# A change to a kernel

A Trainium2 kernel in raw Bass. Each change is traced through the code before it is run; then its result is given, and at the end why.

## The inputs

From the reference program:

~~~python
D_MODEL = 2048
BATCH = 1
SEQ = 256
DEPTH = 1
CHUNK = 64
H_A = 8
DK_A = 128
DV_A = 128
D_A = H_A * DK_A
H_B = 8
DH_B = 128
D_B = H_B * DH_B
N_PAST_CHUNKS = 8
BAND = N_PAST_CHUNKS + 1
REL_FUTURE = CHUNK - 1
REL_PAST = 2 * CHUNK - 1
N_REL = REL_FUTURE + REL_PAST + 1
D_FF = -(-8 * D_MODEL // (3 * 256)) * 256
N_IN = 4 * D_A + 3 * D_B + 2 * D_MODEL
EPS = 1e-6
HEAD_DIM = 128
MIX_WIDTH = D_MODEL
NSA_HEADS = MIX_WIDTH // 2 // HEAD_DIM
NSA_KV_GROUPS = 2
NSA_HPG = NSA_HEADS // NSA_KV_GROUPS
MOBA_HEADS = MIX_WIDTH // 2 // HEAD_DIM
CMP_LEN = 32
CMP_STRIDE = 16
CMP_HIDDEN = HEAD_DIM
SEL_LEN = 64
SEL_TOPK = 16
WINDOW = 512
MOBA_BLOCK = 256
MOBA_TOPK = 3
D_FF_2 = 4 * D_MODEL
ROPE_THETA = 10000.0
NSA_Q_CHUNK = 64
MOBA_Q_CHUNK = 16
NSA_Q_W = NSA_HEADS * HEAD_DIM
NSA_KV_W = NSA_KV_GROUPS * HEAD_DIM
NSA_GATE_W = 3 * NSA_HEADS
MOBA_W = MOBA_HEADS * HEAD_DIM
IN_WIDTHS = (NSA_Q_W,) + (NSA_KV_W,) * 6 + (NSA_GATE_W, MOBA_W, MOBA_W, MOBA_W)
def setup_inputs(seed=0):
    out = dict(first_inputs(seed))
    for name, value in second_inputs(seed + 1).items():
        if name != "x":
            out[name + "_2"] = value
    return out
def setup_inputs(seed=0):
    import zlib
    import numpy as np
    out = dict(_drawn_inputs(seed))
    spreads = {}
    factors = {'b_gate': 8.0,
     'norm_mix': 5.456,
     'norm_ffn': 15.317,
     'hgrn_lb_logits': 2.867,
     'hgrn_out_gain': 7.875,
     'q_gain': 8.0,
     'k_gain': 8.0,
     'rel_bias': 22.733,
     'b_ada_2': 12.529,
     'pre_norm_mix_2': 47.143,
     'post_norm_mix_2': 200.0,
     'cmp_k_pos_2': 64.0,
     'cmp_v_pos_2': 165.602,
     'pre_norm_ffn_2': 200.0,
     'post_norm_ffn_2': 200.0,
     'cmp_k_w1_2': 4.017,
     'cmp_k_w2_2': 4.114,
     'cmp_v_w1_2': 3.511,
     'cmp_v_w2_2': 2.873}
    for name, (base, spread) in spreads.items():
        noise = np.random.default_rng([zlib.crc32(name.encode()), seed]).standard_normal(out[name].shape)
        drawn = base * np.exp(spread * noise) if base else spread * noise
        out[name] = __import__('jax').numpy.asarray(drawn.astype(out[name].dtype))
    for name, factor in factors.items():
        out[name] = (out[name] * factor).astype(out[name].dtype)
    return out
~~~

## The kernel

This version passes the check below. Parts that the changes do not touch are left out, as marked.

~~~python
from contextlib import ExitStack
import numpy as np
import concourse.bass as bass
from concourse import mybir
F32 = mybir.dt.float32
F32R = mybir.dt.float32r
U8 = mybir.dt.uint8
ACT = mybir.ActivationFunctionType
ALU = mybir.AluOpType
AX = mybir.AxisListType
ds = bass.ds
P = 128
T = 256
TT = T // P
D = 2048
KT = D // P
H = 8
# ... lines 18 to 27 left out
SCALE = float(P) ** -0.5
# ... lines 29 to 31 left out
KU = 2
GCOL = 512
# ... lines 34 to 36 left out
GT = GCOL // P
# ... lines 38 to 54 left out
N_PAIRED = 7
EXT = 384
# ... lines 57 to 126 left out
def build(nc, A, out, scratch):
    with ExitStack() as ctx:
# ... lines 129 to 131 left out
        def S(name):
            if name not in sems:
                sems[name] = ctx.enter_context(nc.semaphore(name))
            return sems[name]
# ... lines 136 to 144 left out
        arena = sb("arena", [P, 11 * BLK + BLK // 2])
# ... lines 146 to 161 left out
        acc = ctx.enter_context(nc.psum_tensor("acc", [P, 2, 2 * GCOL], F32))
        W = ctx.enter_context(nc.psum_tensor("W", [P, 4, 512], F32))
        Wf = W[:].rearrange("p a b -> p (a b)")
        def blk(i, n=1):
            return arena[:, i * BLK:int((i + n) * BLK)]
# ... lines 167 to 170 left out
        def V(name, n=1, at=0):
            return col[:, COLS[name] + at:COLS[name] + at + n]
# ... lines 173 to 188 left out
        mT = tiles(blk(0, 2))
# ... lines 190 to 194 left out
        TH = H * P
# ... lines 196 to 213 left out
        def tokens(ap):
            return ap.rearrange("p (t n) -> p t n", t=TT)
# ... lines 216 to 219 left out
        def bank(x, i, j):
            return x[32 * i:32 * i + 32, j * 256:(j + 1) * 256]
        def cols(ap, c):
            return ap[:, :, c * GCOL:(c + 1) * GCOL]
        X = tokens(blk(2, 2))
        gtmp = blk(4, 0.5)
        gt2 = tokens(gtmp)
        act32 = blk(5)
        junk = blk(6).rearrange("p (c t n) -> p c t n", c=2, t=TT)
        O = tokens(blk(0, 2))
        OB = tokens(blk(8, 2))
        rowB = blk(7)
        h32 = tiles(blk(4, 2))
        turned = Wf[:, 0:2 * GCOL]
        UP = [acc[:, (PHASES["ffn2"][1] + h) % 2] for h in range(2)]
        DOWN = [Wf[:, 0:2 * GCOL], Wf[:, 2 * GCOL:], UP[0], UP[1]]
# ... lines 236 to 241 stand in the diff
        vwin = arena[:, 2560:3072].rearrange("p (t n) -> p t n", t=TT)
        cx = blk(9)
        cxp = [y[:].rearrange("p a b -> p (a b)")[:, 0:60 * CMP_LEN].rearrange("p (l e c) -> p l e c", e=2, c=30)
               for y in (yH, yL)]
        hidP = W[0:60, 3, 0:256].rearrange("p (k n) -> p k n", k=2)
        hidS = W[:, 3, 256:316].rearrange("p (k c) -> p k c", k=2)
# ... lines 248 to 255 left out
        roped = [tokens(b[:, 0:1024]) for b in turns]
        swung = [tokens(b[:, 1024:2048]) for b in turns]
# ... lines 258 to 310 left out
        def _(sp):
            pl = Place()
            def load(src, shape=None, split=True):
# ... lines 314 to 316 left out
                dst = raw[:, s].rearrange("p (k n) -> p k n", k=shape or KU)
                sp.dma_start(dst, src).then_inc(landed[s], 16)
                pl.u += 1
                if split and pl.follows():
                    m, k0 = (pl.a + pl.oa) * GT + pl.j // 2, pl.j % 2 * UW
# ... lines 322 to 325 left out
            def group(w, c0, units, k0=0):
                for u in range(units):
                    load(wv[w][:, k0 + u * KU:k0 + (u + 1) * KU, c0:c0 + GCOL])
# ... lines 329 to 334 left out
            sp.dma_start(col[:], A["cols"]).then_inc(S("cols_in"), 16)
            for u in range(8):
                src = A["xT"].rearrange("(k p) t -> p k t", p=P)[:, KU * u:KU * (u + 1)]
                sp.dma_start(x0[:, KU * u:KU * (u + 1)], src).then_inc(S(f"x_in{u}"), 16)
# ... lines 339 to 439 left out
            for t in range(TT):
                for c in range(4):
                    sp.wait_ge(S("x_done"), 4 * t + c + 1)
                    sp.dma_start(out[t * P:(t + 1) * P, c * GCOL:(c + 1) * GCOL], cols(X, c)[:, t]).then_inc(S("stored"), 16)
            sp.wait_ge(S("stored"), 128)
        @block.gpsimd
        def _(pool):
            def gate_bias(n):
                src = bass.AP(A["b_gate"].tensor, n * GCOL, [[0, P], [1, GCOL]])
                pool.dma_start(brow[n], src).then_inc(S(f"bias_in{n % 2}"), 16)
# ... lines 450 to 464 left out
            src = bass.AP(scratch.tensor, 0, [[1, P], [EXT, H], [1, T]])
            pool.dma_start(tiles(HK), src).then_inc(S("hk_in"), 16)
# ... lines 467 to 472 left out
            pool.dma_start(X, A["x"].rearrange("(t p) n -> p t n", p=P)).then_inc(S("x_again"), 16)
# ... lines 474 to 495 left out
        def _(act):
            pl = Place()
            def hi():
# ... lines 499 to 502 left out
                act.activation(whi[:, v], raw[:, s], ACT.Copy).then_inc(S("w_hi"), 1)
# ... lines 504 to 507 left out
            def group(units=8, hooks={}, begin=0):
                for u in range(begin, units):
                    hi()
                    if u in hooks:
                        hooks[u]()
                pl.g += 1
# ... lines 514 to 526 left out
            def root(k):
                act.wait_ge(S("nm_tot"), k)
                act.activation(rs[:, k], tot, ACT.Sqrt, bias=epsc, scale=1.0 / D).then_inc(S("nm_root"), 1)
            def norm_hi(k, c, h32):
                act.wait_ge(S("h_ready"), 4 * (k - 1) + c + 1)
                act.activation(hH[:, 4 * c:4 * c + 4], h32[:, 4 * c:4 * c + 4], ACT.Copy).then_inc(S("h_hi"), 1)
            def modulated(index, shift):
                for u in range(8):
                    if u in (4, 6):
                        hi()
                    for j in (2 * u, 2 * u + 1):
                        act.wait_ge(S("h_mod"), 16 * (index - 2) + j + 1)
# ... lines 539 to 550 left out
                def run():
                    act.wait_ge(S(f"x_rows{t}"), 16)
                    act.activation(blk(6 + t), xn0[:, t], ACT.Square, accum_out=tot[:, t:t + 1]).then_inc(S("x_sq"), 1)
                return run
            def first_root():
                act.wait_ge(S("tables_in"), 16)
                act.wait_ge(S("x_sq"), TT)
                act.activation(rs[:, 0], tot, ACT.Sqrt, bias=epsc, scale=1.0 / D).then_inc(S("nm_root"), 1)
# ... lines 559 to 561 left out
            def evac_sig(g, v, dst, sem):
                def run():
                    if g == 0:
                        act.wait_ge(S("rs0_in"), 1)
                    a = tokens(full(g, v))
                    for t in range(TT):
                        ins = act.activation(dst[:, t], a[:, t], ACT.Sigmoid, scale=rs[:, 0, t:t + 1])
                    ins.then_inc(S(sem), 1)
                return run
            def evac_copy(g, v, dst, sem, scaled=True):
                def run():
                    a = tokens(full(g, v))
                    if scaled:
                        for t in range(TT):
                            ins = act.activation(dst[:, t], a[:, t], ACT.Identity, scale=rs[:, 0, t:t + 1])
                    else:
                        ins = act.activation(dst, a, ACT.Copy)
                    ins.then_inc(S(sem), 1)
                return run
            def q_copy(i):
                def run():
                    act.wait_ge(S("fq_turn"), 2 + i + 1)
                    src = acc[:, i].rearrange("p (h t s) -> p t h s", h=GT, t=TT)
                    for t in range(TT):
                        ins = act.activation(by_tile(qa, t, slice(GT * i, GT * (i + 1))), src[:, t], ACT.Copy)
                    ins.then_inc(S("q_in"), 1)
# ... lines 588 to 592 left out
            def level_exp(l):
                def run():
                    act.wait_ge(S("c_diff"), l)
                    k, q = dec[:, 0:TH], dec[:, TH:2 * TH]
                    src = q if l < N_PAIRED else Cb[:, TH:2 * TH]
                    act.activation(k, k, ACT.Exp, scale=-1.0)
                    act.activation(q, src, ACT.Exp).then_inc(S("c_exp"), 1)
                return run
            def values_copy():
                act.wait_ge(S("i_mm"), 1)
                act.activation(iav[:, 1], Wf[:, 1024:2048], ACT.Copy).then_inc(S("i_in"), 1)
# ... lines 604 to 623 left out
            hv = lambda b, i: halfv(tokens(b), i)
# ... lines 625 to 640 left out
            def off_copy():
                act.wait_ge(S("lvl"), N_PAIRED + 1)
                act.activation(reversed_last(off.rearrange("p (h s) -> p h s", h=H)), Wf[:, 0:TH].rearrange("p (h s) -> p h s", h=H), ACT.Copy)\
                   .then_inc(S("off_in"), 1)
            def head_square(k):
                def run():
                    src = (ob, qb, kb)[k]
                    if k == 0:
                        act.wait_ge(S("o_mm"), 1)
                        act.wait_ge(S("ext_out"), 16)
                        act.activation(ob, Wf, ACT.Copy).then_inc(S("o_in"), 1)
                        act.wait_ge(S("o_in"), 1)
                    else:
                        act.wait_ge(S("hn_sum"), k)
                        act.wait_ge(S("qk_in"), 4)
                    act.activation(Cb, src, ACT.Square).then_inc(S("hn_sq"), 1)
                return run
            def head_root(k):
                def run():
                    act.wait_ge(S("hn_sum"), k + 1)
                    act.activation(rr[:, 0], rr[:, 2], ACT.Sqrt, bias=epsc, scale=1.0 / P).then_inc(S("hn_root"), 1)
                return run
            def ya_hi():
                act.wait_ge(S("hn_turn"), 1)
                for h in range(H):
                    ins = act.activation(yH[:, h], Wf[:, h * T:(h + 1) * T], ACT.Identity, scale=V("out_gain", 1, h))
                ins.then_inc(S("y_hi"), 1)
            def head_copy(k):
                def run():
                    x, g = ((qb, q_scale), (kb, V("k_gain")))[k - 1]
                    act.wait_ge(S("hn_turn"), k + 1)
                    act.activation(backward(x) if k == 1 else x.rearrange("p (j t) -> p j t", t=P),
                                   Wf.rearrange("p (j t) -> p j t", t=P), ACT.Identity, scale=g).then_inc(S("hn_done"), 1)
                return run
            def gate_sig(n, dst):
                def run():
                    act.wait_ge(S("gate_lin"), n + 1)
                    x = cols(dst, n % 4)
                    act.activation(x, x, ACT.Sigmoid).then_inc(S("gate_in"), 1)
# ... lines 680 to 686 left out
            def att(n, n0, n1):
                if n0 <= n - 3 < n1 and jobs[n - 3][7]:
                    kind, q, k, vs, y, head, fst, lst, gt = jobs[n - 3]
                    act.wait_ge(S("att_pv"), n - 3 + 1)
                    src = W[:, 3, (head % 2) * T:(head % 2 + 1) * T].rearrange("p (j t) -> p j t", t=P)
                    act.activation(backward(y) if kind == "bias" else y.rearrange("p (j t) -> p j t", t=P), src, ACT.Copy)\
                       .then_inc(S("att_y"), 1)
                    if n - 3 in pair_of:
# ... lines 695 to 700 left out
                        act.activation(pair_dst(p, (yH, yH, hH)), pair_src(p), ACT.Copy).then_inc(S("pair_hi"), 1)
                if n0 <= n - 2 < n1:
# ... lines 703 to 707 left out
                    act.activation(pt2[:, m % 2, 0:width], W[:, 2, 0:width], ACT.Copy).then_inc(S("att_pt"), 1)
                if n0 <= n < n1:
                    kind = jobs[n][0]
                    act.wait_ge(S("att_neg"), n + 1)
                    for t, (a, b) in enumerate(parts(kind)):
                        p = sb3[:, n % 3, a:b]
                        ins = act.activation(p, p, ACT.Exp, bias=stat[:, 1, n % 3, t:t + 1],
                                             scale=1.0 if kind == "bias" else SCALE,
# ... lines 716 to 729 left out
            def merged_hi(c):
                act.wait_ge(S("w_used"), PHASES["proj_b"][0])
                act.wait_ge(S("m_turn"), c + 1)
                act.activation(hH[:, 4 * c:4 * c + 4], tiles(turned), ACT.Copy).then_inc(S("m_hi"), 1)
# ... lines 734 to 749 left out
                hi()
            pl.g += 1
            def square_x1(c):
                def run():
                    act.wait_ge(S("x1"), c + 1)
                    token_square(1, c, X)
# ... lines 756 to 780 stand in the diff
            hi_x1(2)()
            hi()
            square_x1(3)()
            hi()
            evac_x1(3)()
            hi_x1(3)()
            root(1)
            G1 = PHASES["ffn1"][1]
            def ffn_sig(g, vpos):
                act.wait_ge(S("w_used"), vpos)
                a = tokens(acc[:, g % 2])
                for t in range(TT):
                    ins = act.activation(gt2[:, t], a[:, t], ACT.Sigmoid, scale=rs[:, 1, t:t + 1])
                ins.then_inc(S("ff_sig"), 1)
            def product_hi(q):
                act.activation(in_banks(yH[:, q]), by_bank(gated_turned), ACT.Copy).then_inc(S("ff_hi"), 1)
            def shift(i, n):
                for b in range(i, i + n):
                    ins = act.activation(bank(gated_turned, b % 4, b // 4), bank(banked, b // 4, b % 4), ACT.Copy)
                if i + n == 16:
                    ins.then_inc(S("ff_moved"), 1)
            def ffn1(begin, down, n):
                if down:
                    pl.phase("ffn1")
                    for u in range(12):
                        hi()
                        if u == 4:
                            act.wait_ge(S("ff_bank"), n)
# ... lines 809 to 817 left out
                if down:
                    act.wait_ge(S("ff_moved"), n)
                    act.wait_ge(S("w_used"), pl.v + pl.ov - 13)
                    product_hi(slice(0, GT))
# ... lines 822 to 832 left out
            act.wait_ge(S("ff_bank"), 11)
            shift(0, 16)
            act.wait_ge(S("ff_moved"), 11)
            product_hi(slice(GT, 2 * GT))
# ... lines 837 to 840 left out
            for c, ahead in enumerate((0, 2, 1, 1)):
# ... lines 842 to 844 left out
                token_square(2, c, X, TT if c < 3 else 1)
# ... lines 846 to 848 left out
            act.activation(wgh, wg, ACT.Copy).then_inc(S("wg_hi"), 1)
            def values(g, v, dst):
                def run():
                    act.wait_ge(S("w_used"), v)
                    act.activation(dst, tokens(acc[:, g % 2])[:, :, T:], ACT.Copy).then_inc(S("kv_in"), 1)
                return run
            def headed(e, g, dst, width=1024):
                def run():
                    act.wait_ge(S("rope_turn"), e + 1)
                    act.activation(dst, acc[:, g % 2, 0:width], ACT.Copy).then_inc(S("headed"), 1)
# ... lines 859 to 862 left out
            def row_copy(n):
                def run():
                    act.wait_ge(S("row_mm"), n + 1)
                    act.activation(rowT, W[0:KT, 2, 0:P], ACT.Copy).then_inc(S("row_sb"), 1)
                return run
            group(hooks={3: values(gg, v2 + 8, roped[0][:, :, T:]), 6: headed(0, gg, blk(0, 0.5)), 7: row_copy(0)})
            def x_hi(kind):
                def run():
                    act.wait_ge(S("cx"), kind + 1)
                    src = cx[:, kind * 1024:kind * 1024 + 960].rearrange("p (l c) -> p l c", c=30)
                    act.activation(cxp[kind][:, :, 0], src, ACT.Copy).then_inc(S("cx_hi"), 1)
                return run
            def also(*fs):
                return lambda: [f() for f in fs]
            group(hooks={5: x_hi(0), 6: also(headed(1, gg + 1, qn[:, 0:1024]), x_hi(1))})
# ... lines 878 to 880 left out
            def gates_rows():
                act.wait_ge(S("gates_mm"), 1)
                act.activation(gateT, W[0:2 * N_GATE, 2, 0:T], ACT.Copy).then_inc(S("gates_rows"), 1)
# ... lines 884 to 887 left out
            def kvc_copy():
                act.wait_ge(S("cmp_kv"), 1)
                act.activation(kcT.rearrange("p g c -> p (g c)"), W[:, 0, 0:2 * P], ACT.Copy)
                act.activation(vcm.rearrange("p g c -> p (g c)"), W[:, 0, 2 * P:4 * P], ACT.Copy)\
# ... lines 892 to 949 left out
                def run():
                    act.wait_ge(S("o_sum"), c + 1)
                    token_square(3, c, O)
# ... lines 953 to 987 left out
            def turned_hi(n, h, dst):
                act.wait_ge(S("f2_turn"), 2 * n - 1 + h)
                act.activation(dst[:, 4 * h:4 * h + 4], tiles(act_turned[h]), ACT.Copy).then_inc(S("f2_hi"), 1)
# ... lines 991 to 1063 left out
        def _(pe):
# ... lines 1065 to 1067 left out
            def group(units, xh, xl, free, k0=0, ready=None, mid=None, hooks={}, a=None, tile=None):
# ... lines 1069 to 1071 left out
                for u in range(units):
# ... lines 1073 to 1075 left out
                    def products(x, w, start, stop):
                        for k in range(KU):
# ... lines 1078 to 1080 left out
                            first = start and u == 0 and k == 0
# ... lines 1082 to 1100 left out
            def halved_group(units, xh, xl, free, ready=None, a=None):
# ... lines 1102 to 1104 left out
                for t in range(TT):
                    for u in range(units):
                        v = (pl.v + u) % NSPLIT
                        def products(x, w, start, stop):
                            for k in range(KU):
                                kt = u * KU + k
                                first = start and u == 0 and k == 0
# ... lines 1112 to 1127 left out
            def h_ready(index, part):
                def run(u):
                    if u % 2 == 0:
                        pe.wait_ge(S(part), 4 * (index - 1) + u // 2 + 1)
                return run
            def turn(src, ps, sem):
# ... lines 1134 to 1136 left out
                ins.then_inc(S(sem), 1)
            def row_turn(n, a):
                def run():
                    pe.wait_ge(S("row_cols"), n + 1)
                    pe.transpose(W[0:KT, 2, 0:P], modA[:, a], ident).then_inc(S("row_mm"), 1)
# ... lines 1142 to 1145 left out
            def modulated(index, k, rs_count, odd, summed, warm):
                def chunk(c):
                    def run():
                        pe.wait_ge(S(summed[0]), summed[1][c])
                        if c >= 2:
                            pe.wait_ge(S("h_mod"), 16 * (index - 2) + 4 * (c - 2) + 4)
                        turn(cols(X, c), odd if c % 2 else turned, "h_turn")
# ... lines 1153 to 1164 left out
            def mod_ready(index):
                def run(u):
                    pe.wait_ge(S("h_mod_lo"), 8 * (index - 2) + u + 1)
                return run
            def mod_tile(index):
                def run(kt):
                    pe.wait_ge(S("h_mod_hi"), 16 * (index - 2) + kt + 1)
# ... lines 1172 to 1207 left out
            def fq_turn(e):
                def run():
                    pe.wait_ge(S("sig_f" if e < 2 else "q_silu"), e % 2 + 1)
                    for m in range(GT):
                        for t in range(TT):
                            ins = pe.transpose(acc[:, e % 2, m * T + t * P:m * T + (t + 1) * P],
                                               fq[e % 2][:, t, m * P:(m + 1) * P], ident)
                    ins.then_inc(S("fq_turn"), 1)
                return run
            def head_turn(k):
                def run():
                    pe.wait_ge(S("hn_in"), k + 1)
                    if k == 1:
                        pe.wait_ge(S("y_lo"), 1)
                    if k == 2:
                        pe.wait_ge(S("hn_done"), 1)
                    x = tokens((ob, qb, kb)[k])
                    for h in range(H):
                        for t in range(TT):
                            ins = pe.transpose(Wf[:, h * T + t * P:h * T + (t + 1) * P], x[:, t, h * P:(h + 1) * P], ident)
                    ins.then_inc(S("hn_turn"), 1)
# ... lines 1229 to 1278 left out
            def also(*fs):
                return lambda: [f() for f in fs]
# ... lines 1281 to 1285 left out
            group(8, hH, hL, (), ready=x_ready)
# ... lines 1287 to 1310 left out
            def pair_ready(first):
                def run(u):
                    pe.wait_ge(S("pair_lo"), first + u + 1)
                return run
            for i in range(4):
                group(4, yH, yL, (("gate_lin", 3 + i) if i < 2 else ("pa_in", i - 1),), ready=y_ready,
# ... lines 1317 to 1321 left out
            def turn_merged(c):
                def run():
                    pe.wait_ge(S("merged"), c + 1)
                    if c:
                        pe.wait_ge(S("m_lo"), c)
                    turn(cols(M, c), turned, "m_turn")
                return run
            for i in range(4):
                group(4, yH, yL, (("gate_lin", 7 + i) if i < 2 else ("pb_in", i - 1),), ready=pair_ready(0),
                      hooks={2: turn_merged(i - 1)} if i else {})
            def merged_ready(u):
                if u % 2 == 0:
# ... lines 1334 to 1347 stand in the diff
                group(8, hH, hL, free[0:1], ready=None if down else h_ready(1, "h_hi"),
                      mid=None if down else h_ready(1, "h_lo"), hooks=hooks)
                group(8, hH, hL, free[1:2])
                if down:
                    down1(n, (("ff_g", n + 1), ("ff_act", n + 1)))
            def down1(n, free, last=False):
                pe.wait_ge(S("ff_lo"), n)
                for g in range(4):
                    group(2, yH, yL, free[g:g + 1] if g < 2 else (("ff_sum", (n - 1) * 4 + g - 1),),
                          k0=GT if last else 0)
            ffn1(0, (("x1", 3), ("x1", 4)), False, hooks={1: lambda: turn_x1(3)})
            ffn1(1, (("ff_g", 1), ("ff_act", 1)), True)
# ... lines 1360 to 1365 left out
            def rope_turn(e, g, heads=GT):
                def run():
                    pe.wait_ge(S("roped"), e + 1)
                    for m in range(heads):
                        for t in range(TT):
                            ins = pe.transpose(acc[:, g % 2, m * T + t * P:m * T + (t + 1) * P],
                                               roped[e][:, t, m * P:(m + 1) * P], ident)
                    ins.then_inc(S("rope_turn"), 1)
# ... lines 1374 to 1421 left out
            hooks = {u: also(cmp_unit(u // 4, u % 4), also_sel.get(u, lambda: None)) for u in range(8)}
# ... lines 1423 to 1428 left out
            for j in range(6):
# ... lines 1430 to 1433 left out
                if j == 5:
# ... lines 1435 to 1438 left out
                    hooks[7] = also(hooks[7], slot(n, N_B, N_N))
# ... lines 1440 to 1447 left out
            for i, at in enumerate(((2, 3), (0, 2, 3), (0, 2, 3), (0, 2, 3))):
# ... lines 1449 to 1452 left out
                group(4, yH, yL, frees[i:i + 1], ready=pair_ready(4), hooks=hooks)
# ... lines 1454 to 1456 left out
            for i in range(3):
                group(4, hH, hL, frees[i:i + 1], ready=pair_ready(8))
            halved_group(4, hH, hL, frees[3:4], ready=pair_ready(8))
            later3 = modulated(3, 4, 3, acc[:, (PHASES["ffn2"][1] + 1) % 2], ("x_mix", (5, 6, 7, 8)), (14, 8, 8))
            def down2(n, free, hooks={}, last=False):
                pe.wait_ge(S("f2_lo"), 2 * n)
                for g in range(3 if last else 4):
                    group(4, hH if last else yH, hL if last else yL, free[g], hooks=hooks.get(g, {}), a=DOWN[g])
                if last:
                    halved_group(4, hH, hL, free[3], a=DOWN[3])
            def ffn2(n):
                pl.phase("ffn2")
                first, second = ("f2_sum", 4 * n - 5) if n > 1 else ("f2_relu", 1), ("f2_sum", 4 * n - 4) if n > 1 else ("f2_relu", 2)
                group(8, hH, hL, (first,), a=UP[0])
# ... lines 1471 to 1481 left out
        def _(dve):
# ... lines 1483 to 1509 left out
            def modulation(n, c0, c1, staged):
# ... lines 1511 to 1515 left out
                then(dve.tensor_tensor(mod[:, c0:c1], mod[:, c0:c1], V("b_ada", c1 - c0, c0), ALU.add))
            def scaled(a, gain, scale, add):
                return dve.scalar_tensor_tensor(out=modA[:, a], in0=mod[:, scale:scale + 16], scalar=add,
                                                in1=V(gain, 16), op0=ALU.add, op1=ALU.mult)
            def group(units=8, hooks={}, begin=0):
                for u in range(begin, units):
                    lo()
                    if u in hooks:
                        hooks[u]()
                pl.g += 1
            def token_total(k):
                dve.wait_ge(S("nm_sq"), 4 * k)
                dve.tensor_reduce(tot, ssq[:].rearrange("p c t -> p t c"), AX.X, ALU.add).then_inc(S("nm_tot"), 1)
            def token_rstd(k):
                dve.wait_ge(S("nm_root"), k + 1)
                dve.reciprocal(rs[:, k], rs[:, k]).then_inc(S("rs_in"), 1)
                dve.wait_ge(S("rs_in"), k)
            def h_low(index, h32, c):
                dve.wait_ge(S("h_hi"), 4 * (index - 1) + c + 1)
                q = slice(4 * c, 4 * c + 4)
                dve.tensor_tensor(hL[:, q], h32[:, q], hH[:, q].bitcast(F32), ALU.subtract).then_inc(S("h_lo"), 1)
# ... lines 1537 to 1543 stand in the diff
                                                 scalar=modA[:, a, j:j + 1], in1=rsrow,
                                                 op0=ALU.mult, op1=ALU.mult).then_inc(S("h_mod"), 1)
                def low(u):
                    dve.wait_ge(S("h_mod_hi"), 16 * (index - 2) + 2 * u + 2)
                    for j in (2 * u, 2 * u + 1):
                        ins = dve.scalar_tensor_tensor(out=hL[:, j], in0=h32[:, j], scalar=mod[:, shift + j:shift + j + 1],
                                                       in1=hH[:, j].bitcast(F32), op0=ALU.add, op1=ALU.subtract)
                    ins.then_inc(S("h_mod_lo"), 1)
                if index == 2:
                    token_total(k)
                    token_rstd(k)
                dve.wait_ge(S("rs_turn"), index - 1)
# ... lines 1556 to 1559 left out
                if index == 3:
# ... lines 1561 to 1566 left out
                if index == 3:
# ... lines 1568 to 1579 left out
            def x_low(u):
                dve.wait_ge(S("x_hi"), u + 1)
                for j in (2 * u, 2 * u + 1):
                    ins = dve.scalar_tensor_tensor(out=hL[:, j], in0=x0[:, j], scalar=V("norm_mix", 1, j),
# ... lines 1584 to 1591 left out
            l0, l1 = V("lb", H), V("lb", H, H)
# ... lines 1593 to 1603 left out
            def bounds():
                then(dve.tensor_scalar(q_scale, V("q_gain"), SCALE, None, ALU.mult))
# ... lines 1606 to 1620 left out
            def forget(i):
                def run():
                    dve.wait_ge(S("fq_turn"), i + 1)
                    f = Cb.rearrange("p (t h s) -> p t h s", t=TT, h=H)
                    heads = slice(GT * i, GT * (i + 1))
                    for h in range(4):
                        ins = dve.tensor_scalar(f[:, :, 4 * i + h], tokens(acc[:, i, h * T:(h + 1) * T]),
# ... lines 1628 to 1647 left out
            def silu(i, g, dst, signal, done):
                def run():
                    dve.wait_ge(S(signal), i + 1)
                    for t in range(TT):
                        ins = dve.scalar_tensor_tensor(out=dst[:, t], in0=tokens(acc[:, g % 2])[:, t],
                                                       scalar=rs[:, 0, t:t + 1], in1=dst[:, t],
                                                       op0=ALU.mult, op1=ALU.mult)
                    ins.then_inc(S(done), 1)
# ... lines 1656 to 1658 left out
            def silu_g(i):
                return silu(i, 6 + i, tokens(ga)[:, :, i * GCOL:(i + 1) * GCOL], "sig_g", "g_in")
# ... lines 1661 to 1667 left out
            def take(l):
# ... lines 1669 to 1672 left out
                for t in range(TT):
                    if l:
                        dims = [[P, H], [2 * b, P // (2 * b)], [1, b]]
                        at = t * b
                        dst = strided(ST, TH + P - 1, [[P, H], [-2 * b, P // (2 * b)], [-1, b]]) if t else strided(ST, b, dims)
                        mask = strided(lmask[:, (l + 1) * P:(l + 2) * P], at, [[0, H]] + dims[1:])
                    else:
                        dims = [[P, H], [1, P]]
                        at = t * TH
                        dst = by_tile(ST, t)
# ... lines 1683 to 1697 left out
                def run():
                    take(l - 1)
                    diff(l)
                return run
            def decayed(l):
                def run():
                    dve.wait_ge(S("c_exp"), l + 1)
                    k, q = dec[:, 0:TH], dec[:, TH:2 * TH]
                    if l < N_PAIRED:
                        b = 1 << l
                        k, q = packed(k, b), packed(q, b)
                        dve.tensor_tensor(k, k, earlier(ka, b), ALU.mult)
                        dve.tensor_tensor(q, q, later(qa, b), ALU.mult).then_inc(S("c_done"), 1)
                    else:
                        dve.tensor_tensor(k, k, ka[:, 0:TH], ALU.mult)
                        dve.tensor_tensor(q, q, qa[:, TH:2 * TH], ALU.mult).then_inc(S("c_done"), 1)
                return run
            def also(*fs):
                return lambda: [f() for f in fs]
# ... lines 1717 to 1730 left out
            def head_reduce(k):
                def run():
                    dve.wait_ge(S("hn_sq"), k + 1)
                    if k:
                        dve.wait_ge(S("hn_root"), k)
                    dve.tensor_reduce(rr[:, 2], Cb.rearrange("p (j d) -> p j d", d=P), AX.X, ALU.add)\
                       .then_inc(S("hn_sum"), 1)
                return run
            def head_apply(k):
                def run():
                    dve.wait_ge(S("hn_root"), k + 1)
                    then(dve.reciprocal(rr[:, 1], rr[:, 0]))
                    x = (ob, qb, kb)[k].rearrange("p (j d) -> p j d", d=P)
                    if k == 0:
                        then(dve.tensor_tensor(ob, ob, ga, ALU.mult))
                    dve.tensor_tensor(x, x, rr[:, 1].unsqueeze(2).to_broadcast([P, 2 * H, P]), ALU.mult)\
                       .then_inc(S("hn_in"), 1)
                return run
            def ya_low():
                dve.wait_ge(S("y_hi"), 1)
                for h in range(H):
                    ins = dve.scalar_tensor_tensor(out=yL[:, h], in0=Wf[:, h * T:(h + 1) * T], scalar=V("out_gain", 1, h),
                                                   in1=yH[:, h].bitcast(F32), op0=ALU.mult, op1=ALU.subtract)
                ins.then_inc(S("y_lo"), 1)
            def gate_lin(n, dst):
                def run():
# ... lines 1757 to 1762 left out
                    for t in range(TT):
                        ins = dve.scalar_tensor_tensor(out=cols(dst, n % 4)[:, t], in0=tokens(acc[:, g % 2])[:, t],
# ... lines 1765 to 1812 left out
            def by_gate_a(i):
                def run():
                    m = cols(M, i)
                    dve.wait_ge(S("gate_in"), i + 1)
                    dve.wait_ge(S("w_used"), PHASES["proj_a"][0] + 4 * (i + 1))
                    dve.tensor_tensor(m, m, tokens(acc[:, (PHASES["proj_a"][1] + i) % 2]), ALU.mult).then_inc(S("pa_in"), 1)
                return run
            def by_gate_b(i):
                def run():
                    g, m = cols(sgb, i), cols(M, i)
                    dve.wait_ge(S("gate_in"), i + 5)
                    dve.wait_ge(S("w_used"), PHASES["proj_b"][0] + 4 * (i + 1))
                    dve.tensor_tensor(g, g, tokens(acc[:, (PHASES["proj_b"][1] + i) % 2]), ALU.mult).then_inc(S("pb_in"), 1)
                    dve.wait_ge(S("pb_in"), i + 1)
                    dve.wait_ge(S("pa_in"), i + 1)
                    dve.tensor_tensor(m, m, g, ALU.add).then_inc(S("merged"), 1)
# ... lines 1829 to 1837 left out
            def merged_low(c):
                q = slice(4 * c, 4 * c + 4)
                dve.wait_ge(S("m_hi"), c + 1)
                dve.tensor_tensor(hL[:, q], tiles(turned), hH[:, q].bitcast(F32), ALU.subtract).then_inc(S("m_lo"), 1)
            group(4, hooks={3: gate_lin(7, sgb)})
            group(4, hooks={3: by_gate_b(0)})
            for i in range(2, 4):
                group(4, hooks={2: lambda: merged_low(i - 2), 3: by_gate_b(i - 1)})
            def add_x(i):
                def run():
                    if i == 0:
                        dve.wait_ge(S("x_again"), 16)
# ... lines 1850 to 1856 stand in the diff
            lo(1)
            by_gate_b(3)()
            lo(1)
            merged_low(3)
            lo(3)
            pl.g += 1
            for i in range(1, 4):
                hooks = {3: add_x(i - 1)}
                if i == 3:
                    hooks[6] = lambda: h_low(1, mT, 0)
# ... lines 1867 to 1869 left out
            h_low(1, mT, 1)
            lo()
            h_low(1, mT, 2)
            lo()
            add_x(3)()
            lo()
            h_low(1, mT, 3)
            token_total(1)
            lo(2)
            token_rstd(1)
            def product_low(n, q=slice(0, GT)):
# ... lines 1881 to 1892 stand in the diff
                x = cols(X, g)
                dve.tensor_tensor(x, x, tokens(acc[:, (PHASES["ffn1"][1] + g) % 2]), ALU.add).then_inc(S("ff_sum"), 1)
            def ffn1(n, begin, before, down):
                here = lambda: pl.v + pl.ov
                if down and not begin:
                    pl.phase("ffn1")
                if before:
# ... lines 1900 to 1906 left out
                def gated(dst, a, sem):
                    for t in range(TT):
                        ins = dve.scalar_tensor_tensor(out=dst[:, t], in0=tokens(a)[:, t], scalar=rs[:, 1, t:t + 1],
                                                       in1=gt2[:, t], op0=ALU.mult, op1=ALU.mult)
                    ins.then_inc(S(sem), 1)
# ... lines 1912 to 1914 left out
                lo(3)
                if down:
                    product_low(n)
                lo(1)
                if not down:
                    pl.phase("ffn1")
                lo(4)
# ... lines 1922 to 1928 stand in the diff
                    lo(2)
                    add_down(1, n, here() - 4)
            ffn1(0, 6, False, False)
            ffn1(1, 4, False, True)
            with dve.Fori(0, 9) as i:
                pl.enter(i, 32, 24, 6, 1)
                ffn1(i + 2, 0, True, True)
            pl.leave(9, 32, 24, 6, 1)
            add_down(2, 10, pl.v - 2)
            product_low(11, slice(GT, 2 * GT))
# ... lines 1939 to 1953 left out
            last = cols(X, 3)[:, 1]
# ... lines 1955 to 1959 left out
            def rotated(e, g, v, heads=GT):
                def run():
                    dve.wait_ge(S("w_used"), v)
                    if e in (0, 3, 4):
                        dve.wait_ge(S("kv_in"), (0, 3, 4).index(e) + 1)
# ... lines 1965 to 1969 left out
                    tab = lambda name: tokens(rope[name]).unsqueeze(2).to_broadcast([P, TT, heads, P])
                    a, r, w = h(tokens(acc[:, g % 2])), h(roped[e]), h(swung[e])
# ... lines 1972 to 1977 left out
            def blocks(kind):
                def run():
                    dve.wait_ge(S("headed"), 1)
                    base = arena[:, 0:1]
                    src = bass.AP(base.tensor, base.offset + kind * 2 * T,
                                  [list(base.ap[0]), [1, CMP_LEN], [T, 2], [CMP_STRIDE, N_CMP]])
                    pos = V("v_pos" if kind else "k_pos", CMP_LEN)
                    pos = bass.AP(pos.tensor, pos.offset, [list(pos.ap[0]), [1, CMP_LEN], [0, 2], [0, N_CMP]])
                    o = cx[:, kind * 1024:kind * 1024 + 960].rearrange("p (l g c) -> p l g c", g=2, c=N_CMP)
                    dve.tensor_tensor(o, src, pos, ALU.add).then_inc(S("cx"), 1)
                return run
            def blocks_low(kind):
                def run():
                    src = cx[:, kind * 1024:kind * 1024 + 960].rearrange("p (l c) -> p l c", c=30)
                    dve.wait_ge(S("cx_hi"), kind + 1)
                    dve.tensor_tensor(cxp[kind][:, :, 1], src, cxp[kind][:, :, 0].bitcast(F32), ALU.subtract)\
                       .then_inc(S("cx_lo"), 1)
# ... lines 1995 to 2017 left out
            group(hooks={3: also(hidden_rows, rotated(3, gg + 3, v2 + 39, 2)), 5: hidden})
            pl.phase("moba")
            n = N_B
            for j in range(6):
# ... lines 2022 to 2025 left out
                if j == 0:
                    hooks[3] = also(rotated(4, gg + 4, v2 + 48, 2), hooks[3])
# ... lines 2028 to 2046 left out
            def wo_add(i):
                def run():
                    dve.wait_ge(S("wo_in"), i + 1)
                    dve.wait_ge(S("w_used"), PHASES["wo"][0] + 16 + 4 * (i + 1))
                    o = cols(O, i)
                    dve.tensor_tensor(o, o, tokens(acc[:, (PHASES["wo"][1] + i) % 2]), ALU.add).then_inc(S("o_sum"), 1)
                return run
            def by_row(c, summed, rows):
                def run():
                    dve.wait_ge(S(summed[0]), summed[1] + c + 1)
                    dve.wait_ge(S("row_in"), 16 * rows)
                    r = rowB[:, c * GCOL:(c + 1) * GCOL].unsqueeze(1).to_broadcast([P, TT, GCOL])
                    dve.tensor_tensor(cols(OB, c), cols(O, c), r, ALU.mult).then_inc(S("by_row"), 1)
# ... lines 2060 to 2069 left out
            def half_sum(t):
                dve.wait_ge(S("w_used") if t else S("first_half"), used if t else 4)
                o = cols(O, 3)[:, t]
                dve.tensor_tensor(o, o, tokens(acc[:, (PHASES["wo"][1] + 3) % 2])[:, t], ALU.add).then_inc(S("o_half"), 1)
                dve.wait_ge(S("o_half"), t + 1)
                dve.tensor_tensor(cols(OB, 3)[:, t], o, rowB[:, 3 * GCOL:4 * GCOL], ALU.mult).then_inc(S("by_row"), 1)
            def half_total(t):
                dve.tensor_reduce(tot[:, t:t + 1], ssq[:, :, t], AX.X, ALU.add).then_inc(S("half_tot"), 1)
            def half_rstd(k, t, n, sem="half_rs"):
                dve.wait_ge(S("half_root"), n)
                return dve.reciprocal(rs[:, k, t:t + 1], rs[:, k, t:t + 1]).then_inc(S(sem), 1)
# ... lines 2081 to 2108 left out
            def block_turns(src, dst, at, n, sem):
# ... lines 2110 to 2115 left out
                if at + n == 16:
                    ins.then_inc(S(sem), 1)
            def square(i, n):
                dve.wait_ge(S("f2_relu"), 2 * n + i + 1)
                dve.tensor_tensor(act32[:, i * 1024:(i + 1) * 1024], gtmp, gtmp, ALU.mult).then_inc(S("f2_act"), 1)
# ... lines 2121 to 2129 left out
            def add_down2(g, n, v):
# ... lines 2131 to 2136 left out
                dve.tensor_tensor(o, o, tokens(DOWN[g]), ALU.add).then_inc(S("f2_sum"), 1)
# ... lines 2138 to 2197 left out
            for t in range(TT):
# ... lines 2199 to 2205 left out
                dve.tensor_reduce(tot[:, t:t + 1], ssq[:, :, t], AX.X, ALU.add).then_inc(S("half_tot"), 1)
# ... lines 2207 to 2216 left out
def kernel(**inputs):
# ... lines 2218 to 2236 left out
    A = {n: nc.dram_tensor(f"in_{n}", a.shape, mybir.dt.from_np(a.dtype), kind="ExternalInput").ap()
         for n, a in arrays.items()}
    out = nc.dram_tensor("out", (T, D), F32, kind="ExternalOutput").ap()
    scratch = nc.dram_tensor("bias_ext", (H, EXT), F32, kind="Internal").ap()
# ... lines 2241 to 2243 left out
~~~

## The check

Each version is built for the chip and then run in the instruction-level simulator with its race detector on. The run must end, and the outputs must be finite and agree with the reference within bounds. A version can fail by a data race, a semaphore race, a deadlock, NaN or inf, wrong values, a read of memory that it has not written, or a refusal by the build. The simulator fills memory that was never written with NaN and refuses most reads of bytes that still belong to an earlier tile.

## Change 1, to the kernel above

~~~diff
--- before.py
+++ after.py
@@ -236,6 +236,7 @@
         banked = act32[:, 1024:2048]
         gated_turned = blk(8)[:, 0:1024]
         act_turned = [blk(10)[:, h * 1024:(h + 1) * 1024] for h in range(2)]
+        x_banked = [blk(4)[:, 1024:2048], blk(5)[:, 1024:2048]]
         kvc = tiles(blk(0, 0.5))
         ksel, kwin = tiles(arena[:, 1024:1536]), tiles(arena[:, 1536:2048])
         vsel = arena[:, 2048:2560].rearrange("p (t n) -> p t n", t=TT)
@@ -756,25 +757,42 @@
                 return run
             def evac_x1(c):
                 def run():
-                    act.wait_ge(S("h_turn"), c + 1)
-                    if c == 0:
-                        act.wait_ge(S("m_lo"), 4)
-                    for m in range(4):
+                    act.wait_ge(S("x_moved") if c < 2 else S("h_turn"), c + 1 if c < 2 else c - 1)
+                    moved = gated_turned.rearrange("p (a m t c) -> p m t a c", a=4, m=GT, c=32)
+                    for m in range(GT):
                         j = 4 * c + m
-                        ins = act.activation(mT[:, j], turned[:, m * T:(m + 1) * T], ACT.Identity,
-                                             scale=V("norm_ffn", 1, j))
+                        o, x = mT[:, j], turned[:, m * T:(m + 1) * T]
+                        if c < 2:
+                            o, x = o.rearrange("p (t a c) -> p t a c", t=TT, c=32), moved[:, m]
+                        ins = act.activation(o, x, ACT.Identity, scale=V("norm_ffn", 1, j))
                     ins.then_inc(S("h_ready"), 1)
+                return run
+            def shift_x1(c, first, count):
+                def run():
+                    if first == 0:
+                        act.wait_ge(S("x_bank"), c + 1)
+                        if c:
+                            act.wait_ge(S("h_ready"), c)
+                    for b in range(first, first + count):
+                        ins = act.activation(bank(gated_turned, b % 4, b // 4), bank(x_banked[c], b // 4, b % 4), ACT.Copy)
+                    if first + count == 16:
+                        ins.then_inc(S("x_moved"), 1)
                 return run
             def hi_x1(c):
                 def run():
                     act.wait_ge(S("w_used"), PHASES["out"][0] + 24 + 2 * c + 2)
                     norm_hi(1, c, mT)
                 return run
-            for i in range(1, 4):
-                hooks = {4: square_x1(i - 1), 6: evac_x1(i - 1)}
-                if i == 3:
-                    hooks |= {5: hi_x1(0), 7: hi_x1(1)}
-                group(hooks=hooks)
+            def also(*fs):
+                return lambda: [f() for f in fs]
+            group(hooks={4: also(square_x1(0), shift_x1(0, 0, 2)), 5: shift_x1(0, 2, 2), 6: shift_x1(0, 4, 2),
+                         7: shift_x1(0, 6, 2)})
+            group(hooks={0: shift_x1(0, 8, 2), 1: shift_x1(0, 10, 2), 2: shift_x1(0, 12, 2),
+                         3: also(shift_x1(0, 14, 2), evac_x1(0)), 4: also(square_x1(1), shift_x1(1, 0, 2)),
+                         5: shift_x1(1, 2, 2), 6: shift_x1(1, 4, 2), 7: shift_x1(1, 6, 2)})
+            group(hooks={0: shift_x1(1, 8, 2), 1: shift_x1(1, 10, 2), 2: shift_x1(1, 12, 2),
+                         3: also(shift_x1(1, 14, 2), evac_x1(1)), 4: square_x1(2), 5: hi_x1(0), 6: evac_x1(2),
+                         7: hi_x1(1)})
             pl.phase("ffn1_first")
             hi()
             hi()
@@ -1334,14 +1352,14 @@
                     pe.wait_ge(S("m_lo"), u // 2 + 1)
             def turn_x1(c):
                 pe.wait_ge(S("x1"), c + 1)
-                if c == 0:
+                if c == 2:
                     pe.wait_ge(S("m_lo"), 4)
-                if c:
+                else:
                     pe.wait_ge(S("h_ready"), c)
                 turn(cols(X, c), turned, "h_turn")
             pl.phase("out")
             for i in range(4):
-                hooks = {3: lambda: turn_x1(i - 1)} if i else {1: turn_merged(3)}
+                hooks = {0: {1: turn_merged(3)}, 3: {3: lambda: turn_x1(2)}}.get(i, {})
                 group(8, hH, hL, (("pb_in", 3 + i) if i < 2 else ("x1", i - 1),), ready=merged_ready, hooks=hooks)
             def ffn1(n, free, down, hooks={}):
                 pl.phase("ffn1" if down else "ffn1_first")
@@ -1537,7 +1555,7 @@
             def modulated(k, index, a, shift, odd):
                 rsrow = blk(0)[:, 0:T]
                 def evac(u):
-                    dve.wait_ge(S("h_turn"), 4 * (index - 1) + u // 2 + 1)
+                    dve.wait_ge(S("h_turn"), 4 * (index - 2) + 2 + u // 2 + 1)
                     ps = odd if u // 2 % 2 else turned
                     for j in (2 * u, 2 * u + 1):
                         dve.scalar_tensor_tensor(out=h32[:, j], in0=ps[:, j % 4 * T:(j % 4 + 1) * T],
@@ -1850,7 +1868,15 @@
                     dve.wait_ge(S("w_used"), PHASES["out"][0] + 8 * (i + 1))
                     x = cols(X, i)
                     dve.tensor_tensor(x, x, tokens(acc[:, (PHASES["out"][1] + i) % 2]), ALU.add).then_inc(S("x1"), 1)
-                return run
+                    if i < 2:
+                        bank_turn(cols(X, i), x_banked[i], ("x1", i + 1), "x_bank")
+                return run
+            def bank_turn(src, dst, ready, sem):
+                dve.wait_ge(S(ready[0]), ready[1])
+                for t in range(TT):
+                    x = src[:, t].rearrange("p (m j f) -> p j m f", j=4, f=32)
+                    ins = dve.transpose(dst.rearrange("p (j m t c) -> p t j m c", j=4, t=TT, c=32)[:, t], x)
+                ins.then_inc(S(sem), 1)
             pl.phase("out")
             lo(3)
             merged_low(2)
@@ -1881,12 +1907,6 @@
                 dve.wait_ge(S("ff_hi"), n)
                 dve.tensor_tensor(in_banks(yL[:, q]), by_bank(gated_turned), in_banks(yH[:, q].bitcast(F32)), ALU.subtract)\
                    .then_inc(S("ff_lo"), 1)
-            def bank_turn(src, dst, ready, sem):
-                dve.wait_ge(S(ready[0]), ready[1])
-                for t in range(TT):
-                    x = tokens(src)[:, t].rearrange("p (m j f) -> p j m f", j=4, f=32)
-                    ins = dve.transpose(dst.rearrange("p (j m t c) -> p t j m c", j=4, t=TT, c=32)[:, t], x)
-                ins.then_inc(S(sem), 1)
             def add_down(g, n, v):
                 dve.wait_ge(S("w_used"), v)
                 dve.wait_ge(S("ff_sum"), (n - 1) * 4 + g) if not isinstance(n, int) or (n - 1) * 4 + g > 0 else None
@@ -1922,7 +1942,7 @@
                 dve.wait_ge(S("w_used"), here() - 4)
                 dve.wait_ge(S("ff_g"), n + 1)
                 gated(tokens(act32[:, 0:1024]), acc[:, (PHASES["ffn1"][1] + 1) % 2], "ff_act")
-                bank_turn(act32[:, 0:1024], banked, ("ff_act", n + 1), "ff_bank")
+                bank_turn(tokens(act32[:, 0:1024]), banked, ("ff_act", n + 1), "ff_bank")
                 if down:
                     lo(2)
                     add_down(0, n, here() - 4)
~~~

### Trace

1. The hunks.
   - Arena: `x_banked` names `blk(4)[:, 1024:2048]` and `blk(5)[:, 1024:2048]`.
   - ACT: `evac_x1` reads `gated_turned` for c = 0, 1 and `turned` for c = 2, 3. `shift_x1` and `also` are new, on semaphores `x_bank` and `x_moved`; the hooks of the three out groups are rewritten.
   - PE: `turn_x1` now runs only for c = 2 and 3, with its waits swapped.
   - DVE: `modulated` takes a new `h_turn` base. `add_x` calls `bank_turn` for i < 2. `bank_turn` moves earlier, and its ffn1 caller wraps the source in `tokens`.

2. Sizes of the new name. `act_turned` slices `blk(10)` into two 1024 halves and X is `tokens(blk(2, 2))` with rows of 2048, so BLK is 2048 and each half holds 2 x 512 fp32. `x_banked[1]` is the same bytes as `banked`; `x_banked[0]` is the upper half of block 4, beside `gtmp`. No space is added.

3. Does the transposed layout come back as features by tokens? In `bank_turn`, `src[:, t]` is `(m j f)` with m = 4, j = 4, f = 32, and the 32x32 blocks are transposed separately, as the Trainium skill's VectorE page says. Thus `x_banked[32I+f, (j m t c)]` = X[32I+c, t, (m j f)]. Each j takes 4*2*32 = 256 columns, the width that `bank` uses. `shift_x1` sends partition block b//4, column block b%4 to partition block b%4, column block b//4, so `gated_turned[32j+f, (I m t c)]` results. Partition 32j+f is the feature in tile m. For example, b = 6 moves I = 1, j = 2 to partitions 64..95, columns 256..511.

4. `moved` splits `(a m t c)` with a = 4, m = 4, c = 32, giving t = 2, and reorders to `m t a c`. Then `moved[:, m]` is [P, 2, 4, 32] and token t*128 + a*32 + c. The output `mT[:, j]` of 256 splits as `(t a c)` to [P, 2, 4, 32]. Shapes and order agree, and the scale is still `V("norm_ffn", 1, j)`.

5. Operand legality. The transpose source is now `cols(X, i)[:, t]`, 512 contiguous fp32 of a row; its split gives strides 32, 128, 1 with counts 4, 4, 32, the form the old source had. The ffn1 caller passes `tokens(act32[:, 0:1024])`, which is what the function formerly made itself. ACT copies start at partitions that are multiples of 32 and stay in SBUF. `bank_turn` is defined before the first group that runs `add_x(0)`, and both `run` bodies keep their `return run`.

6. DVE read after write: could the transpose read X before the add lands? The skill says VectorE's drain does not make this safe without a semaphore. `bank_turn` begins `dve.wait_ge(S("x1"), i + 1)`, and the add carries that increment; closed for i = 0 and 1.

7. ACT order on `gated_turned`. `shift_x1(0, 0, 2)` waits `x_bank` 1, attached to the second of the two transposes on a strict FIFO engine. Pieces run at 0, 2, 4, 6, 8, 10, 12 and 14; only 14 + 2 == 16 increments `x_moved`. `evac_x1(0)` waits `x_moved` 1. For c = 1 the first piece waits `x_bank` 2 and `h_ready` 1, the increment on the last read of chunk 0, so overwriting is held. `evac_x1(1)` waits `x_moved` 2.

8. The removed wait in `evac_x1(0)` was `m_lo` 4. Does anything lose cover? DVE runs `merged_low(3)` in the out prologue, before the group that holds `add_x(0)`. `x_bank` 1 therefore follows all four `m_lo` increments in the DVE queue, and ACT reaches mT only through it. On PE the first write of `turned` is now `turn_x1(2)`, which takes the `m_lo` 4 wait itself. `turn_x1(3)` waits `h_ready` 3, the end of `evac_x1(2)` reading `turned`.

9. Can the new bytes still have readers? Placements of M and `sgb` are left out. `merged_low(3)` waits `m_hi` 4, ACT's `merged_hi(3)` waits `m_turn` 4, and that is PE's last read of M; `by_gate_b(3)` precedes it on DVE. So any of M and `sgb` in blocks 4, 5 or 8 is finished with before `x_banked` is written. DMA destinations in the left-out pool lines cannot be checked here.

10. Later owners. ffn1 writes `banked` on DVE after `token_rstd(1)`, which waits the root that ACT issues after both shifts. ffn1's `shift` overwrites `gated_turned` on ACT after `ff_bank`, behind `h_ready` 2 through `h_hi`. `h32` on `blk(4, 2)` is written by the later `modulated`.

11. Semaphore counts. `h_turn` gets 2 increments from x1 instead of 4. `evac_x1(2)` waits 2 - 1 = 1 and `evac_x1(3)` waits 2. In `modulated`, index 2 gives 0 + 2 + u//2 + 1 = 3..6, index 3 gives 7..10, matching four turns each after two. `h_ready` still rises 1..4 in chunk order, so `norm_hi(1, c)` is unchanged.

12. Is there a cycle? ACT, second out group: after `hi` 4 it waits `x1` 1 and `x_bank` 1; DVE gives both at its hook 3, having needed units 0..3, `x_again` 16 and PE's first eight products (`w_used` + 8). Third group: the same with `x1` 2, `x_bank` 2. Fourth group: hook 3 finishes chunk 1, hook 4 waits `x1` 3, hook 5 waits `w_used` + 26. Hook 6 waits `h_turn` 1 from PE's hook 3, which needs `x1` 3 from DVE hook 3. Hook 7 waits `w_used` + 28, unit 3 of that group. DVE hook 6 needs `h_hi` 1, issued at ACT hook 5. `turn_x1(3)` needs `h_ready` 3, issued at ACT hook 6, before the ffn1 prologue. Every wait points backward.

13. PE hooks: the `.get(i, {})` table yields `turn_merged(3)` only at i = 0 and `turn_x1(2)` only at i = 3. The frees `("x1", i - 1)` still count adds, since `x1` is still incremented only by the add. PSUM: DVE transposes touch SBUF only, so no bank gains an accessor.

14. Weighing: layout, counts, reuse of `gated_turned` and queue order all close. The riskiest access is DVE's first write of `x_banked[0]` over block 4's old contents; `merged_low(3)` behind `m_hi` 4 closes it for the printed users. What remains is a left-out occupant or `h_turn` waiter. The forecast is a pass.

Verdict before the run: it passes the check (chance of passing: 82 in 100).

### Result

The version passed the check. It also gave the right result on a Trainium2 chip.

## Why change 1 passed

A near version failed with a data race:

~~~text
RaceCondition: Single-core race (core 0)
WRITE(arena) without proper synchronization with prior op READ(arena) which is Activation instruction #388, but this WRITE is only synchronized with Activation instructions through #387.
Prior Instruction I-3546 : ACT Activation wait:S[x_moved]>=1 out=[dt.float32@arena_set:[[23552, 128], [1, 256]]] in=[dt.float32@arena_set+16384:[[23552, 128], [32, 2], [256, 4], [1, 32]], 0, dt.float32@col_set+16:[[282, 128], [1, 1]], 0] func=ActivationFunctionType.Identity 
[cut]
~~~

From that version to this one:

~~~diff
--- before.py
+++ after.py
@@ -772,4 +772,6 @@
                     if first == 0:
                         act.wait_ge(S("x_bank"), c + 1)
+                        if c:
+                            act.wait_ge(S("h_ready"), c)
                     for b in range(first, first + count):
                         ins = act.activation(bank(gated_turned, b % 4, b // 4), bank(x_banked[c], b // 4, b % 4), ACT.Copy)
~~~

The likeliest place to break is the second use of `gated_turned`. `evac_x1(0)` reads it through `moved`, then `shift_x1(1, 0, 2)` rewrites it from `x_banked[1]`, both on ACT with no other engine necessarily between. This version holds the rewrite with `if c:` and `act.wait_ge(S("h_ready"), c)`. For c = 1 that waits for the increment on the last of the four reads of chunk 0.

The near version lacks only those two lines. Its message names the prior READ: an Identity that waits `x_moved` at 1, with input at arena offset 16384. That is 8 x 2048, the start of `blk(8)`, where `gated_turned` lies. The output at offset 0 makes it the m = 0 pass of `evac_x1(0)`. The racing WRITE is cut off in the print; likely it is the first piece of `shift_x1(1, 0, 2)`. The message says that it was synchronized with Activation instructions only through #387, one short of the read, #388. The `x_bank` wait does not cover that read.

The rule comes from the message together with the two added lines, since the print cuts off the write: ACT program order alone did not count as ordering a write after an earlier ACT read. The Trainium skill says that back-to-back ACTIVATEs overlap, but records no measurement of this hazard on ScalarE. The near version on a chip: not run.

The trace in hindsight. Step 7 decided it: it names the `h_ready` 1 wait on the first piece of chunk 1 as what holds the overwrite, and that is the line the near version lacked. The closing step instead named the first write of `x_banked[0]` as the riskiest access, while the near version's race lay in `gated_turned`. Step 9 rested on left-out placements of `M` and `sgb` and left-out Pool DMA lines. The pass settles those doubts, and that of a left-out `h_turn` waiter, for the simulated program.

To carry over. When a staging buffer is filled and drained by the same ScalarE queue and then filled again, look for a wait on the drain's last increment before the refill; here program order alone was reported as a race.
